# A change to a kernel

A Trainium2 kernel in raw Bass. Each change is traced through the code before it is run; then its result is given, and at the end why.

## The inputs

From the reference program:

~~~python
D_MODEL = 1024
BATCH = 1
SEQ = 2048
DEPTH = 2
GRID_W = 64
CTX_LEN = 256
N_EVEN = (DEPTH + 1) // 2
N_ODD = DEPTH // 2
EPS = 1e-6
GLA_HEADS = 4
GLA_DK = 64
GLA_DV = 128
GLA_GATE_RANK = 16
GLA_TAU = 16.0
GLA_CHUNK = 64
MLA_HEADS = 4
MLA_Q_RANK = 256
MLA_KV_RANK = 128
MLA_NOPE = 128
MLA_ROPE = 64
MLA_V = 128
ROPE_BASE = 10000.0
Q_BLOCK = 128
FOURIER_GROUPS = 4
FOURIER_GW = D_MODEL // FOURIER_GROUPS
D_FF = 2816
N_EXPERTS = 8
TOP_K = 2
D_FF_EXPERT = 3584
IN_SPLITS = (GLA_HEADS * GLA_DK, GLA_HEADS * GLA_DK, GLA_HEADS * GLA_DV, GLA_GATE_RANK, GLA_GATE_RANK,
             GLA_HEADS * GLA_DV, MLA_Q_RANK, MLA_KV_RANK, MLA_ROPE)
D_IN = (2 * GLA_HEADS * GLA_DK + 2 * GLA_HEADS * GLA_DV + 2 * GLA_GATE_RANK
        + MLA_Q_RANK + MLA_KV_RANK + MLA_ROPE)
MIX_WIDTH = GLA_HEADS * GLA_DV + MLA_HEADS * MLA_V
kernel_name = "hybrid_gla_mla_fnet_moe_dit"
~~~

The reference program's inputs, by name, type and shape:

~~~text
x: float32 [1, 2048, 1024]
c: float32 [1, 1024]
ctx: float32 [1, 256, 1024]
c_ctx: float32 [1024]
w_mod: float32 [2, 1024, 6144]
b_mod: float32 [2, 6144]
g_mix_pre: float32 [2, 1024]
g_mix_post: float32 [2, 1024]
g_ffn_pre: float32 [2, 1024]
g_ffn_post: float32 [2, 1024]
e_w_in: float32 [1, 1024, 2016]
e_w_gate_f: float32 [1, 16, 256]
e_b_gate_f: float32 [1, 256]
e_w_gate_b: float32 [1, 16, 256]
e_b_gate_b: float32 [1, 256]
e_gla_norm: float32 [1, 128]
e_q_norm: float32 [1, 256]
e_w_uq: float32 [1, 256, 768]
e_kv_norm: float32 [1, 128]
e_w_ukv: float32 [1, 128, 1024]
e_w_o: float32 [1, 1024, 1024]
e_w1: float32 [1, 1024, 2816]
e_w3: float32 [1, 1024, 2816]
e_w2: float32 [1, 2816, 1024]
o_w_o: float32 [1, 1024, 1024]
o_w_router: float32 [1, 1024, 8]
o_w1: float32 [1, 8, 1024, 3584]
o_w3: float32 [1, 8, 1024, 3584]
o_w2: float32 [1, 8, 3584, 1024]
~~~

## The kernel

This version passes the check below. Parts that the changes do not touch are left out, as marked.

~~~python
from contextlib import ExitStack
import numpy as np
import concourse.bass as bass
from concourse import mybir
F32 = mybir.dt.float32
U32 = mybir.dt.uint32
I32 = mybir.dt.int32
ALU = mybir.AluOpType
ACT = mybir.ActivationFunctionType
AXX = mybir.AxisListType.X
P = 128
BANK = 512
D = 1024
KD = D // P
# ... lines 15 to 41 left out
    def sbuf(self, name, shape, dt=F32):
        return self.ctx.enter_context(self.nc.sbuf_tensor(f"{self.name}_{name}", shape, dt))
    def psum(self, name, shape, dt=F32):
        return self.ctx.enter_context(self.nc.psum_tensor(f"{self.name}_{name}", shape, dt))
    def sem(self, name):
        handle = self.ctx.enter_context(self.nc.semaphore(f"{self.name}_{name}"))
        self.numbers.append(handle.num)
        return handle
# ... lines 50 to 53 left out
def enter(nc, cc, w_mod, b_mod, g_mix_pre, g_ffn_pre, g_mix_post, g_ffn_post, src, w, dst, ident_d, cols_d, gate_d):
    NB = 4
# ... lines 56 to 64 left out
    with ExitStack() as ctx:
        m = Memory(nc, ctx, "en")
        W = m.sbuf("w", [P, KD, D_IN])
        X = m.sbuf("x", [P, 2, D])
        XN = m.sbuf("xn", [P, 2, D])
        HT = m.sbuf("ht", [P, 2, KD, P])
# ... lines 71 to 78 left out
        ident = m.sbuf("ident", [P, P])
# ... lines 80 to 94 left out
        w_in = [m.sem(f"w_in{b}") for b in range(NB)]
# ... lines 96 to 106 left out
        wm = w_mod.rearrange("l (k p) n -> l k p n", p=P)
# ... lines 108 to 110 left out
        def _(sp):
            def chunk(c):
# ... lines 113 to 122 left out
                sp.dma_start(CH[:, c % RING], wm[l, k, :, q * WIDE:(q + 1) * WIDE]).then_inc(c_in[c % RING], 16)
            sp.dma_start(ident[:, :], ident_d).then_inc(small_in, 16)
# ... lines 125 to 134 left out
            for b, (a, z) in enumerate(blocks):
                sp.dma_start(W[:, :, a:z], wv[:, :, a:z]).then_inc(w_in[b], 16)
# ... lines 137 to 170 left out
        def _(pe):
            pe.wait_ge(small_in, 64)
            nc.tensor.transpose(psX[:, 0:2 * KD], cin[:, :], ident[0:2 * KD, 0:2 * KD])
            nc.tensor.transpose(psX[:, 2 * KD:6 * KD], vec[:, :], ident[0:4 * KD, 0:4 * KD]).then_inc(t_done, 1)
# ... lines 175 to 229 left out
            for n in range(NA):
                pe.wait_ge(ht_a, n + 1)
                pe.wait_ge(ht_v, n + 1)
                for b in range(NB):
                    if n == 0:
                        pe.wait_ge(w_in[b], 16)
# ... lines 236 to 244 left out
        def _(act):
# ... lines 246 to 264 left out
            def bank(n, b):
# ... lines 266 to 271 left out
                nc.scalar.activation(O[:, n % 2, a:z], psO[:, b, 0:z - a], ACT.Copy).then_inc(banks_a, 1)
            def row(grp):
# ... lines 274 to 277 left out
                nc.scalar.activation(RW[:, :], psM[:, :], ACT.Copy).then_inc(row_out, 1)
# ... lines 279 to 377 left out
def dense(nc, mix_d, w_o, x0_d, gate0, cols, w1, w3, w2, gate1, x1_d, x2_d, ident_d, HX, clear):
    F = w1.shape[2]
    FW = 2 * P
    FC = F // FW
    NB = SEQ // BANK
# ... lines 383 to 387 left out
    WRING = 3
# ... lines 389 to 396 left out
    with ExitStack() as ctx:
# ... lines 398 to 400 left out
        WR = m.sbuf("wr", [P, WRING, KD, FW])
# ... lines 402 to 406 left out
        ident = m.sbuf("ident", [P, P])
# ... lines 408 to 427 left out
        const_in, ident_in, g1_in, eps_set = (m.sem(n) for n in ("const_in", "ident_in", "g1_in", "eps_set"))
        wo_in = [m.sem(f"wo_in{h}") for h in range(2)]
        zero_set, cleared = m.sem("zero_set"), m.software_sem("cleared")
# ... lines 431 to 437 left out
        w_in = [m.sem(f"w_in{s}") for s in range(WRING)]
# ... lines 439 to 480 left out
        def _(sp):
# ... lines 482 to 493 left out
            def load_w(u):
# ... lines 495 to 498 left out
                sp.dma_start(WR[:, u % WRING], (w1v, w3v)[u % 2][u // 2 % FC]).then_inc(w_in[u % WRING], 16)
# ... lines 500 to 515 left out
            sp.dma_start(ident[:, :], ident_d).then_inc(ident_in, 16)
# ... lines 517 to 521 left out
            sp.dma_start(G[:, :], gate0.rearrange("(a n) -> a n", a=1).to_broadcast([P, D])).then_inc(const_in, 16)
            sp.dma_start(mod[:, :, :], cols).then_inc(const_in, 16)
# ... lines 524 to 562 left out
        def _(pe):
# ... lines 564 to 594 left out
            def up(u):
                n, w, s, p = u // 2, u % 2, u % WRING, u // 2 // FC
                def product(at, left, right, start=True):
                    for k in range(HK):
                        last = nc.tensor.matmul(PS[:, at, 0:HB], left[:, k], right[:, k], start=start and k == 0, stop=k == HK - 1, skip_group_check=not start)
                    last.then_inc(prod_done, 1)
                pe.wait_ge(w_in[s], 16 * (u // WRING + 1))
# ... lines 602 to 677 left out
        def _(act):
            act.wait_ge(eps_set, 1)
            def take_mix(n):
# ... lines 681 to 683 left out
                nc.scalar.activation(HM[n % 2][:, 4:8], PS[:, 1].rearrange("p (k n) -> p k n", k=4), ACT.Copy).then_inc(hm_a, 1)
# ... lines 685 to 697 left out
            def modulate(n):
                act.wait_ge(xt_done, n + 1)
                act.wait_ge(const_in, 32)
# ... lines 701 to 704 left out
            def keep(u):
# ... lines 706 to 711 left out
                nc.scalar.activation(TMP[:, w, 0], PS[:, u % 2, 0:HB], ACT.Copy).then_inc(q_done, 1)
# ... lines 713 to 761 left out
        def _(dve):
# ... lines 763 to 768 left out
            def add_x0(n):
                dve.wait_ge(root_o, n + 1)
                dve.wait_ge(const_in, 32)
# ... lines 772 to 915 left out
        def _(pool):
            pool.memset(ZERO[:, :], 0.0).then_inc(zero_set, 1)
            pool.wait_ge(zero_set, 1)
            def weight_sums(u):
                w, s = u % 2, u % WRING
                pool.wait_ge(w_in[s], 16 * (u // WRING + 1))
# ... lines 922 to 959 left out
            for n in range(N):
# ... lines 961 to 971 left out
                for t in range(4 * n, min(4 * n + 4, n_clear)):
                    for c in clear:
                        pool.dma_start(rows(c, t), ZERO[:, :]).then_inc(cleared, 16)
            pool.wait_ge(cleared, 16 * n_clear * len(clear))
def mla(nc, proj_d, q_norm, kv_norm, rope_tok, w_uqT, w_uq_rope, w_ukT, w_ukv, rope_feat, ident_d, mix_d, w2_d, wt_d):
# ... lines 977 to 986 left out
    NB = SEQ // BANK
# ... lines 988 to 992 left out
    PIECES = NE * FC
    PER_T = PIECES // NT
    with ExitStack() as ctx:
# ... lines 996 to 1009 left out
        ident = m.sbuf("ident", [P, P])
# ... lines 1011 to 1026 left out
        X = early[:, 0:XR * WX].rearrange("p (s n) -> p s n", s=XR)
# ... lines 1028 to 1036 left out
        key_in, const_in = m.sem("key_in"), m.sem("const_in")
# ... lines 1038 to 1060 left out
        def _(sp):
# ... lines 1062 to 1067 left out
            sp.dma_start(ident[:, :], ident_d).then_inc(first_in, 16)
# ... lines 1069 to 1076 left out
            sp.dma_start(WUR[:, :, :, :], w_uq_rope.rearrange("(k p) a n -> p k a n", p=P)).then_inc(const_in, 16)
            sp.dma_start(RF[:, :, :], rope_feat).then_inc(const_in, 16)
            sp.dma_start(WV[:, :], w_ukv.rearrange("c (h n) -> c h n", h=HEADS)[:, :, NOPE:NOPE + DV]).then_inc(const_in, 16)
# ... lines 1080 to 1123 left out
        def _(pe):
            pe.wait_ge(first_in, 48)
            def turn_keys(n):
# ... lines 1127 to 1131 left out
                for k in range(2):
                    nc.tensor.transpose(ps[:, 6 + s, k * P:(k + 1) * P], N[:, s, k * P:(k + 1) * P], ident[:, :])
                nc.tensor.transpose(ps[:, 6 + s, 2 * P:3 * P], ckv[:, n], ident[:, :])
                nc.tensor.transpose(ps[:, 6 + s, 3 * P:4 * P], RD[:, s].rearrange("p a n -> p (a n)"), ident[:, :]).then_inc(tr_done, 1)
# ... lines 1136 to 1169 left out
            pe.wait_ge(const_in, 48)
# ... lines 1171 to 1194 left out
            def turn(u, j):
# ... lines 1196 to 1201 left out
                for q in range(a, z):
                    last = nc.tensor.transpose(ps[:, 5 + k % 2, (q - a) * P:(q - a + 1) * P], PM[:, u % 2, q * P:(q + 1) * P], ident[:, :])
# ... lines 1204 to 1217 left out
            def lift(u):
                p = (u - 5) // 2
                if u % 2 == 0 or p < 0:
                    return
                pe.wait_ge(ol_out, p + 1)
                for i in range(2):
                    last = nc.tensor.matmul(psO[:, (2 + i) * P:(3 + i) * P], OL[:, i], WV[:, (2 * p + i) % HEADS], start=True, stop=True)
                last.then_inc(av_done, 1)
            pe.wait_ge(qp_out, NB * HEADS)
            pe.wait_ge(qr_both, 32 * NROPE)
            for u in range(NU + 4):
                if u < NU:
                    latent(u, 0)
                lift(u)
# ... lines 1232 to 1246 left out
        def _(act):
# ... lines 1248 to 1257 left out
            def take_keys(n):
# ... lines 1259 to 1261 left out
                for k in range(2):
                    nc.scalar.activation(cqT[:, k, n * P:(n + 1) * P], ps[:, 6 + n % 2, k * P:(k + 1) * P], ACT.Copy, scale=qn[:, k:k + 1])
                nc.scalar.activation(krT[:, n * P:(n + 1) * P], ps[:, 6 + n % 2, 3 * P:4 * P], ACT.Copy).then_inc(out_a, 1)
# ... lines 1265 to 1267 left out
            def take_query(n):
                b, h = n // HEADS, n % HEADS
                act.wait_ge(qp_done, n + 1)
                nc.scalar.activation(QPA[:, h, b * BANK:(b + 1) * BANK], ps[:, n % 2], ACT.Copy).then_inc(qp_out, 1)
# ... lines 1272 to 1275 left out
            for k in range(2):
                act.wait_ge(wq_done, k + 1)
                nc.scalar.activation(WQ[:, k].rearrange("p h n -> p (h n)"), ps[:, k], ACT.Copy).then_inc(wq_out, 1)
# ... lines 1279 to 1287 left out
            def finish(u):
# ... lines 1289 to 1292 left out
                nc.scalar.activation(OL[:, :, :].rearrange("p h n -> p (h n)"), psO[:, 0:2 * P], ACT.Copy).then_inc(ol_out, 1)
# ... lines 1294 to 1297 left out
                for i in range(2):
                    v = 2 * p + i
                    nc.scalar.activation(MX[:, v // HEADS % 2, v % HEADS * DV:(v % HEADS + 1) * DV], psO[:, (2 + i) * P:(3 + i) * P], ACT.Copy,
# ... lines 1301 to 1310 left out
        def _(dve):
# ... lines 1312 to 1354 left out
            dve.wait_ge(const_in, 48)
# ... lines 1356 to 1369 left out
            def invert(u):
                s = u % 2
                dve.wait_ge(exp_done, (u + 1) * NCH)
                nc.vector.reduce_sum(top[:, s, 2:3], stat[:, s, 1, 0:NCH], AXX).then_inc(sums, 1)
                dve.wait_ge(sums, u + 1)
                nc.vector.reciprocal(INV[:, u:u + 1], top[:, s, 2:3]).then_inc(inv_done, 1)
            for u in range(NU + 1):
# ... lines 1377 to 1381 left out
                if u < NU:
                    for c, (a, z) in enumerate(chunks):
                        dve.wait_ge(s_done, u * NCH + c + 1)
                        last = nc.vector.reduce_max(stat[:, s, 0, c:c + 1], ps[:, c, 0:z - a], AXX)
                    last.then_inc(c_max, 1)
                    dve.wait_ge(c_max, u + 1)
                    nc.vector.reduce_max(top[:, s, 0:1], stat[:, s, 0, 0:NCH], AXX).then_inc(h_max, 1)
# ... lines 1389 to 1393 left out
def gla(nc, proj_d, w_gate, b_gate, cum_d, rest_d, mask_d, ident_d, g, mix_d):
# ... lines 1395 to 1407 left out
    with ExitStack() as ctx:
        m = Memory(nc, ctx, "gl")
        X = m.sbuf("x", [P, 2, 2 * QK])
# ... lines 1411 to 1428 left out
        ident = m.sbuf("ident", [P, P])
# ... lines 1430 to 1438 left out
        first_in, const_in, gates_in, mask_in, gain_in = (m.sem(n) for n in ("first_in", "const_in", "gates_in", "mask_in", "gain_in"))
# ... lines 1440 to 1458 left out
        def _(sp):
            sp.dma_start(ident[:, :], ident_d).then_inc(first_in, 16)
# ... lines 1461 to 1465 left out
            for d in range(2):
                sp.dma_start(CUM[:, d], cum_d[d]).then_inc(const_in, 16)
                sp.dma_start(REST[:, d], rest_d[d]).then_inc(const_in, 16)
# ... lines 1469 to 1494 left out
        def _(pe):
            pe.wait_ge(first_in, 32)
            def low_rank(grp):
# ... lines 1498 to 1500 left out
                for q in range(GT):
                    last = nc.tensor.transpose(psZ[0:2 * RANK, q * P:(q + 1) * P], ZA[:, grp * GT + q], ident[:, :])
# ... lines 1503 to 1529 left out
            def transposes(t):
# ... lines 1531 to 1535 left out
                for h in range(HEADS):
                    nc.tensor.transpose(psT[:, 0, h * P:(h + 1) * P], ER[:, t % 2, 0, h * P:(h + 1) * P], ident[:, :])
                pe.wait_ge(k_scaled, t + 1)
                for h in range(HEADS):
                    last = nc.tensor.transpose(psT[:, 1, h * P:(h + 1) * P], EN[:, h * P:(h + 1) * P], ident[:, :])
# ... lines 1541 to 1577 left out
            pe.wait_ge(const_in, 64)
# ... lines 1579 to 1603 left out
        def _(act):
# ... lines 1605 to 1622 left out
            def take(t):
                act.wait_ge(ds_done, t + 1)
                b = slot_b(2 * t)
                nc.scalar.activation(S[0:C, 2 * t:2 * t + 2].rearrange("p c h v -> p c (h v)"), psS[0:C, :], ACT.Copy)
                nc.scalar.activation(S[C:P, b:b + 2].rearrange("p c h v -> p c (h v)"), psS[C:P, :], ACT.Copy).then_inc(ds_out, 1)
# ... lines 1628 to 1630 left out
            for t in range(NA):
# ... lines 1632 to 1636 left out
                if t >= NC:
                    act.wait_ge(o_done, lat(t))
                    nc.scalar.activation(O[:, t - NC], psS[:, 0], ACT.Copy).then_inc(o_out, 1)
# ... lines 1640 to 1779 left out
ROWS_A, ROWS_B, ROWS_C = 512, 512, 128
# ... lines 1781 to 1785 left out
def fourier(nc, HX, tw1_d, tw2_d, dft_d, alt_d, wa_d, wb_d, x_d, order_d, gate, cols_mix, cols, w_router, iota_d, tri_d, ones_d, rows_d, level_d, x_out, xs_d,
            POS, CT, RI, GG, ident_d):
    GR = 4
    Q = 8
    QW = D // Q
    HALF = BANK // 2
    BLOCKS = (ROWS_A, ROWS_B, ROWS_C)
# ... lines 1793 to 1810 stand in the diff
        mod = m.sbuf("mod", [P, 2, KD])
        modm = m.sbuf("modm", [P, 2, KD])
        ORD = m.sbuf("ord", [P, NT], U32)
        sign = m.sbuf("sign", [P, 2])
        stat = m.sbuf("stat", [P, 6, NT])
        eps = m.sbuf("eps", [P, 1])
        WR = m.sbuf("wr", [P, KD, NE])
        IO = m.sbuf("io", [P, NE])
        TRI = m.sbuf("tri", [P, P])
        ONE = m.sbuf("one", [P, P])
        L = m.sbuf("l", [P, 2, NE])
# ... lines 1822 to 1824 left out
        ON = m.sbuf("on", [P, 2, 2, 2, NE])
        M = m.sbuf("m", [P, 2, 2, NE])
        MS = m.sbuf("ms", [P, NT + 1, NE])
        TMP = m.sbuf("tmp", [P, 2, 2, NE])
        PF = m.sbuf("pf", [P, 2, 2])
        LV = m.sbuf("lv", [P, LEVEL_COLS])
        IOS = m.sbuf("ios", [P, NE])
        REACH = m.sbuf("reach", [P, NE + 1])
# ... lines 1833 to 1839 left out
        psA = m.psum("psA", [P, 2, BANK])
# ... lines 1841 to 1843 left out
        Y = [HX[:, 8 + i] for i in range(4)] + [E[:, i] for i in range(4)]
        YD = len(Y)
        X = [HX[:, 12 + i] for i in range(4)]
        HT = [HX[:, 2 + i].rearrange("p (k n) -> p k n", k=KD) for i in range(2)]
# ... lines 1848 to 1853 stand in the diff
        w_folded = m.sem("w_folded")
        f_done, f_out, mean_shifted = m.sem("f_done"), m.sem("f_out"), m.sem("mean_shifted")
        a_done, at_out, al_out = m.sem("a_done"), m.sem("at_out"), m.sem("al_out")
        u_done, v_done, v_out, y_made = (m.sem(n) for n in ("u_done", "v_done", "v_out", "y_made"))
# ... lines 1858 to 1861 left out
        route_in, l_done, routed, r_done, pos_made, step, total_done, gate_exp, counts_made, gap_made, reached, segs_done, edges_set, turned, past_set, list_done = (
            m.sem(n) for n in ("route_in", "l_done", "routed", "r_done", "pos_made", "step", "total_done", "gate_exp", "counts_made", "gap_made",
# ... lines 1864 to 1871 left out
        def _(sp):
            for r in range(2):
                sp.dma_start(TW[:, 4 * r:4 * r + 4], tw1_d[:, 4 * r:4 * r + 4]).then_inc(tw_in[r], 16)
            sp.dma_start(modm[:, :, :], cols_mix).then_inc(mod_in, 16)
# ... lines 1876 to 1882 stand in the diff
            sp.dma_start(G[:, :], gate.rearrange("(a n) -> a n", a=1).to_broadcast([P, D])).then_inc(const_in, 16)
            sp.dma_start(mod[:, :, :], cols).then_inc(const_in, 16)
            sp.dma_start(ORD[:, :], order_d).then_inc(const_in, 16)
            sp.dma_start(WR[:, :], w_router.rearrange("(k p) e -> p k e", p=P)).then_inc(route_in, 16)
            sp.dma_start(IO[:, :], iota_d.to_broadcast([P, NE])).then_inc(route_in, 16)
            sp.dma_start(TRI[:, :], tri_d).then_inc(route_in, 16)
            sp.dma_start(ONE[:, :], ones_d).then_inc(route_in, 16)
            sp.dma_start(RI[:, :], rows_d).then_inc(route_in, 16)
            sp.dma_start(LV[:, :], level_d).then_inc(route_in, 16)
# ... lines 1892 to 1899 left out
        def _(pool):
            pool.wait_ge(const_in, 96)
            pool.wait_ge(f_done, PA)
            def gather(o):
                for i in range(FIRST[o], FIRST[o + 1]):
# ... lines 1905 to 1909 left out
            def scatter(o):
                pool.wait_ge(pos_made, o + 1)
                for i in range(FIRST[o], FIRST[o + 1]):
# ... lines 1913 to 1927 left out
        def _(pe):
# ... lines 1929 to 1933 left out
            def transform(products, width):
# ... lines 1935 to 1937 left out
                for i, (h, w) in enumerate(products):
                    last = nc.tensor.matmul(psA[:, n % 2, 0:width], h, w, start=i == 0, stop=i == len(products) - 1)
# ... lines 1940 to 1942 left out
            def wait_free(n):
                kind = users[n]
                before = users[:n + 1].count(kind)
                pe.wait_ge({"f": f_out, "a": at_out, "l": al_out}[kind], before)
# ... lines 1947 to 1962 left out
            def channels(b):
                n_rows = BLOCKS[b]
# ... lines 1965 to 1972 left out
                for q in range(2 * GR):
                    n = bank()
                    wait_free(n - 2)
                    for k in range(2):
                        last = nc.tensor.matmul(psA[:, n % 2, 0:n_rows], DF[:, k, q % 2], PQ[:, q // 2 * 2 + k, q % 2, 0:n_rows],
                                                start=k == 0, stop=k == 1)
                    last.then_inc(a_done, 1)
# ... lines 1980 to 1987 stand in the diff
                b, t = TILES[o]
                rs, hs = slice(t * P, (t + 1) * P), slice(h * BANK, (h + 1) * BANK)
                if t == 0 and h == 0:
                    pe.wait_ge(at_out, 2 * GR * (b + 1))
                    pe.wait_ge(al_out, b + 1)
                if o:
                    pe.wait_ge(y_made, 2 * (o - 1) + h + 1)
                for g in range(GR):
                    last = nc.tensor.matmul(psU[:, h, 1], AT[:, 2 * g + 1, rs], WA[:, g, hs], start=g == 0, stop=g == GR - 1)
                last.then_inc(v_done, 1)
            def plus(o, h):
                b, t = TILES[o]
                rs, hs = slice(t * P, (t + 1) * P), slice(h * BANK, (h + 1) * BANK)
                for g in range(GR):
                    nc.tensor.matmul(psU[:, h, 0], AT[:, 2 * g, rs], WP[:, g, hs], start=g == 0, stop=False)
                nc.tensor.matmul(psU[:, h, 0], AL[:, rs], WM[:, hs], start=False, stop=True).then_inc(u_done, 1)
            def transposes(i):
# ... lines 2005 to 2008 left out
                for k in range(KD):
                    last = nc.tensor.transpose(psT[:, k // 4, k % 4 * P:(k % 4 + 1) * P], Y[i % YD][:, k * P:(k + 1) * P], ident[:, :])
                last.then_inc(tr_done, 1)
            def logits(o):
                pe.wait_ge(ht_a, FIRST[o + 1])
                pe.wait_ge(ht_v, FIRST[o + 1])
# ... lines 2015 to 2024 stand in the diff
                if o:
                    pe.wait_ge(pos_made, o)
                for n, i in enumerate(range(FIRST[o], FIRST[o + 1])):
                    nc.tensor.matmul(psA[:, 1, n * NE:(n + 1) * NE], TRI[:, :], M[:, o % 2, n], start=True, stop=False)
                    last = nc.tensor.matmul(psA[:, 1, n * NE:(n + 1) * NE], ONE[:, :], MS[:, i], start=False, stop=True)
                last.then_inc(r_done, 1)
            def period(o):
                turn = list(range(FIRST[o - 1], FIRST[o])) if o else []
                minus(o, 0)
# ... lines 2034 to 2039 stand in the diff
                if turn:
                    transposes(turn[0])
                plus(o, 1)
# ... lines 2043 to 2046 left out
            pe.wait_ge(const_in, 96)
# ... lines 2048 to 2057 left out
            pe.wait_ge(f_out, PA + PB + PC)
            for o in range(4, 8):
                period(o)
            channels(2)
            period(8)
# ... lines 2063 to 2070 stand in the diff
            pe.wait_ge(reached, 1)
            for q in range(2 * NS):
                last = nc.tensor.matmul(psU[0:1, 1, 0, q * (NE + 1):(q + 1) * (NE + 1)], LV[0:LEVELS, 1 + q:2 + q], REACH[0:LEVELS, :],
                                        start=True, stop=True)
            last.then_inc(segs_done, 1)
            pe.wait_ge(edges_set, 1)
            nc.tensor.transpose(psU[0:SEGS, 0, 1, 0:1], PRE, ident[0:1, 0:1])
            nc.tensor.transpose(psU[0:SEGS, 0, 1, 1:2], DIF[:, :], ident[0:1, 0:1]).then_inc(turned, 1)
# ... lines 2079 to 2083 left out
        def _(act):
# ... lines 2085 to 2087 left out
            def take(ch, at, n_rows, bank):
                act.wait_ge(f_done, seen[0] + 1)
                seen[0] += 1
                nc.scalar.activation(PQ[:, ch, :, at:at + n_rows], psA[:, bank % 2, 0:2 * n_rows].rearrange("p (c n) -> p c n", c=2),
                                     ACT.Copy, scale=modm[:, 1, ch:ch + 1]).then_inc(f_out, 1)
            def low(b, bank):
# ... lines 2094 to 2106 stand in the diff
                    if i:
                        act.wait_ge(sq_y, i)
                        act.wait_ge(sq_x, max(0, FIRST[o]))
# ... lines 2110 to 2112 left out
                for i in range(FIRST[o], FIRST[o + 1]):
                    act.wait_ge(summed, i + 1)
                    nc.scalar.activation(junk, X[i % 4], ACT.Square, accum_out=stat[:, 3, i:i + 1]).then_inc(sq_x, 1)
                    act.wait_ge(sq_x, i + 1)
                    nc.scalar.activation(stat[:, 4, i:i + 1], stat[:, 3, i:i + 1], ACT.Sqrt, bias=eps[:, 0:1], scale=1.0 / D).then_inc(root_x, 1)
            def modulate(o):
# ... lines 2119 to 2125 stand in the diff
                    last.then_inc(ht_a, 1)
            bank = 0
            for ch in range(KD):
# ... lines 2129 to 2131 left out
            low(0, bank + 2 * GR)
            bank += 2 * GR + 1
            act.wait_ge(a_done, 2 * GR + 1)
# ... lines 2135 to 2138 left out
            for o in range(9):
# ... lines 2140 to 2143 left out
                if o == 3:
                    low(1, bank + 2 * GR)
                    bank += 2 * GR + 1
                    for ch in range(KD):
                        take(ch, 0, P, bank)
# ... lines 2149 to 2155 stand in the diff
        def _(dve):
            nc.vector.memset(eps[:, :], EPS).then_inc(set_up, 1)
            nc.vector.memset(sign[:, 0:1], 1.0).then_inc(set_up, 1)
# ... lines 2159 to 2164 stand in the diff
                ins.then_inc(fold, 1)
                done[0] += 1
            def settled(n):
                dve.wait_ge(fold, done[0] - n)
            def folds(q):
# ... lines 2170 to 2190 left out
                settled(0)
                then(nc.vector.scalar_tensor_tensor(h2[:, hi], h1[:, lo], half, h2[:, lo], ALU.mult, ALU.add))
                then(nc.vector.scalar_tensor_tensor(h3[:, hi], h0[:, hi], half, h3[:, lo], ALU.mult, ALU.add))
# ... lines 2194 to 2199 stand in the diff
                nc.vector.scalar_tensor_tensor(WP[:, :, :], WB, sign[:, 0:1], WA[:, :, :], ALU.mult, ALU.add).then_inc(w_folded, 1)
                dve.wait_ge(w_folded, 1)
                nc.vector.scalar_tensor_tensor(WA[:, :, :], WB, sign[:, 1:2], WA[:, :, :], ALU.mult, ALU.add).then_inc(w_folded, 1)
            def spectra(b, bank):
                for q in range(2 * GR):
                    dve.wait_ge(a_done, (2 * GR + 1) * b + q + 1)
                    if b and q == 0:
                        dve.wait_ge(u_done, 2 * (4, 8)[b - 1])
                    nc.vector.tensor_copy(AT[:, q, 0:BLOCKS[b]], psA[:, (bank + q) % 2, 0:BLOCKS[b]]).then_inc(at_out, 1)
            def combine(o, h):
                i = FIRST[o]
# ... lines 2211 to 2213 left out
                for n in range(i, FIRST[o + 1]):
# ... lines 2215 to 2220 left out
            def norms(o):
                for i in range(FIRST[o], FIRST[o + 1]):
# ... lines 2223 to 2229 left out
                for i in range(FIRST[o], FIRST[o + 1]):
                    dve.wait_ge(root_x, i + 1)
                    nc.vector.reciprocal(stat[:, 5, i:i + 1], stat[:, 4, i:i + 1]).then_inc(inv_x, 1)
                    dve.wait_ge(inv_x, i + 1)
                    dve.wait_ge(summed, i + 1)
                    nc.vector.tensor_scalar(Y[i % YD], X[i % 4], stat[:, 5, i:i + 1], None, ALU.mult).then_inc(normed, 1)
# ... lines 2236 to 2242 stand in the diff
                last.then_inc(ht_v, 1)
            steps = [0]
            def settle(ins):
                ins.then_inc(step, 1)
                steps[0] += 1
                dve.wait_ge(step, steps[0])
            def route(o):
# ... lines 2250 to 2256 stand in the diff
                for t, i in enumerate(tiles):
                    last = nc.vector.max_index(IX[:, t], TOP[:, i], L[:, t])
                settle(last)
                settle(nc.vector.tensor_copy(IF[:, 0:n, 0:2], IX[:, 0:n, 0:2]))
# ... lines 2261 to 2265 left out
                settle(last)
                settle(nc.vector.tensor_tensor(M[:, o % 2, 0:n], ON[:, o % 2, 0:n, 0], ON[:, o % 2, 0:n, 1], ALU.add))
                for t, i in enumerate(tiles):
                    last = nc.vector.tensor_tensor(MS[:, i + 1], MS[:, i], M[:, o % 2, t], ALU.add)
                    if t + 1 < n:
                        settle(last)
                last.then_inc(routed, 1)
                dve.wait_ge(routed, o + 1)
            def place(o):
                i, n = FIRST[o], FIRST[o + 1] - FIRST[o]
                dve.wait_ge(r_done, o + 1)
                for t in range(n):
                    for k in range(2):
                        last = nc.vector.tensor_tensor(TMP[:, t, k], ON[:, o % 2, t, k], psA[:, 1, t * NE:(t + 1) * NE], ALU.mult)
                settle(last)
                settle(nc.vector.reduce_sum(PF[:, 0:n], TMP[:, 0:n], AXX))
                nc.vector.tensor_copy(POS[:, :, i:i + n], PF[:, 0:n].rearrange("p t k -> p k t")).then_inc(pos_made, 1)
            def period(o):
                turn = list(range(FIRST[o - 1], FIRST[o])) if o else []
# ... lines 2285 to 2291 left out
                combine(o, 1)
                for i in turn[1:]:
                    modulate(i, o - 1)
# ... lines 2295 to 2301 stand in the diff
            dve.wait_ge(mod_in, 16)
            dve.wait_ge(f_out, PA + PB)
            mean = PQ[:, :, 0, ROWS_B // 2]
            nc.vector.scalar_tensor_tensor(mean, modm[:, 0], float(SEQ), mean, ALU.mult, ALU.add).then_inc(mean_shifted, 1)
            dve.wait_ge(route_in, 96)
            settle(nc.vector.memset(MS[:, 0], 0.0))
            settle(nc.vector.tensor_scalar(MS[0:1, 0], IO[0:1, :], float(SEQ), None, ALU.mult))
# ... lines 2309 to 2311 left out
            settle(nc.vector.memset(COD[:, :], 0.0))
            for o in range(9):
                period(o)
                if o == 3:
                    spectra(1, bank)
                    bank += 2 * GR + 1 + PC
# ... lines 2318 to 2321 left out
            for i in range(FIRST[8], FIRST[9]):
# ... lines 2323 to 2327 left out
            nc.vector.scalar_tensor_tensor(REACH[0:LEVELS, 0:NE], psU[0:LEVELS, 0, 0, 0:NE], LV[0:LEVELS, 0:1], IOS[0:LEVELS, :],
# ... lines 2329 to 2336 left out
            settle(nc.vector.reduce_sum(CN[:, :], SEG, AXX))
            nc.vector.tensor_copy(START[:, :, 0:NE], SEG[:, :, 0:NE])
            settle(nc.vector.tensor_scalar(START[:, :, NE], CN[:, :], 0.0, None, ALU.is_equal))
            for b, d in enumerate(SHIFTS):
                settle(nc.vector.tensor_tensor(RUN[:, (b + 1) % 2, PAD:], RUN[:, b % 2, PAD:], RUN[:, b % 2, PAD - d:PAD + SEGS + 1 - d], ALU.add))
            for t, h in enumerate(HALVES):
                last = nc.vector.scalar_tensor_tensor(CODE[:, t], PRE[:, t * (NE + 1):(t + 1) * (NE + 1)], -2.0 * h, FIRST_ROW[:, t], ALU.mult, ALU.add)
            settle(last)
            settle(nc.vector.tensor_tensor(CODE, CODE, TAKEN, ALU.add))
# ... lines 2346 to 2349 left out
            settle(nc.vector.tensor_copy(EDGE[:, :], psU[0:SEGS, 0, 1, 0:2]))
# ... lines 2351 to 2353 left out
            settle(nc.vector.scalar_tensor_tensor(JF[:, :], JOT, 2.0, halves, ALU.mult, ALU.mult))
# ... lines 2355 to 2358 left out
            settle(nc.vector.tensor_scalar(GG[:, 2], GG[:, 1], 1.0, None, ALU.add))
            dve.wait_ge(counts_made, 1)
NE = 8
# ... lines 2362 to 2367 left out
SEGS = NS * (NE + 1)
# ... lines 2369 to 2371 left out
ROWS_END = NE * SEQ + BANK
# ... lines 2373 to 2385 left out
def finish(nc, ys_d, POS, GK, x_d, order_d, gate, out):
    DEPTH = 6
    with ExitStack() as ctx:
        m = Memory(nc, ctx, "fi")
        Y = m.sbuf("y", [P, DEPTH, 2, D])
        X = m.sbuf("x", [P, DEPTH, D])
# ... lines 2392 to 2396 left out
        const_in, order_in, eps_set = m.sem("const_in"), m.sem("order_in"), m.sem("eps_set")
# ... lines 2398 to 2404 left out
        def _(sp):
            sp.dma_start(ORD[:, :], order_d).then_inc(order_in, 16)
            sp.dma_start(G[:, :], gate.rearrange("(a n) -> a n", a=1).to_broadcast([P, D])).then_inc(const_in, 16)
# ... lines 2408 to 2431 left out
        def _(act):
            act.wait_ge(eps_set, 1)
            def weigh(t):
                act.wait_ge(y_in[t % DEPTH], 32 * (t // DEPTH + 1))
                nc.scalar.activation(Y[:, t % DEPTH, 0], Y[:, t % DEPTH, 0], ACT.Copy, scale=GK[:, 0, t:t + 1]).then_inc(first, 1)
# ... lines 2437 to 2445 left out
        def _(dve):
            nc.vector.memset(eps[:, :], EPS).then_inc(eps_set, 1)
            dve.wait_ge(const_in, 16)
# ... lines 2449 to 2464 left out
def experts(nc, xs_d, cols, ident_d, w1, w3, w2, wt, CT, GG, GK, ys_d):
    F = w1.shape[2]
    FW = 2 * P
# ... lines 2468 to 2474 left out
    with ExitStack() as ctx:
# ... lines 2476 to 2478 left out
        X = m.sbuf("x", [P, TILES, D])
        ident = m.sbuf("ident", [P, P])
# ... lines 2481 to 2493 left out
        const_in, share, share_made = (m.sem(n) for n in ("const_in", "share", "share_made"))
# ... lines 2495 to 2528 left out
        def _(sp):
            sp.dma_start(ident[:, :], ident_d).then_inc(const_in, 16)
            sp.dma_start(mod[:, :, :], cols).then_inc(const_in, 16)
# ... lines 2532 to 2546 left out
            e = listed(sp, 1, 0, NE - 1)
# ... lines 2548 to 2551 left out
            for t, h in enumerate(HALVES):
                n, ahead = sized(sp, t)
                per, job = counts(h)
                with sp.Fori(0, n) as i:
                    j = sp.snap((i + ahead).with_bounds(min_val=0, max_val=JOBS))
                    e = listed(sp, 1, j, NE - 1)
# ... lines 2558 to 2583 left out
                    after = listed(sp, 1, sp.snap((j + 1).with_bounds(min_val=1, max_val=JOBS)), NE - 1)
# ... lines 2585 to 2684 left out
        def _(pe):
            pe.sem_inc(prod["p3"], 2)
            pe.wait_ge(const_in, 32)
            def half_turn(x, j):
# ... lines 2689 to 2695 left out
                for k in range(4):
                    last = nc.tensor.transpose(PS[:, bank, k * P:(k + 1) * P], X[:, t, (4 * c + k) * P:(4 * c + k + 1) * P], ident[:, :])
# ... lines 2698 to 2702 left out
            for t, h in enumerate(HALVES):
# ... lines 2704 to 2709 left out
                with pe.Fori(0, n) as i:
# ... lines 2711 to 2716 left out
                    def up(g, s, w, hooks):
                        W, u = (W1, W3)[w], g * 2 + w
                        def product(name, bank, left, right, start=True):
                            for k in range(HK):
                                last = nc.tensor.matmul(PS[:, bank, 0:h], left[:, k], right[k], start=start and k == 0, stop=k == HK - 1,
                                                        skip_group_check=not start)
# ... lines 2723 to 2747 left out
                    def lower(f, s, pair):
# ... lines 2749 to 2774 left out
                        for o, (cols_n, r0, rows_n, c0, width, place) in enumerate(parts, len(whole)):
                            at_o = bank(o)
                            for b in range(2):
                                for c in range(cols_n):
                                    last = nc.tensor.matmul(PS[c * rows_n:(c + 1) * rows_n, at_o, 0:width], A[:, b, r0:r0 + rows_n],
                                                            W2[:, s, b, c0 + c * width:c0 + (c + 1) * width],
                                                            start=b == 0, stop=b == 1, skip_group_check=cols_n > 1)
# ... lines 2782 to 2801 left out
        def _(act):
            act.wait_ge(const_in, 32)
# ... lines 2804 to 2813 left out
            for t, h in enumerate(HALVES):
                n, ahead = sized(act, t)
                with act.Fori(0, n) as i:
                    j = act.snap((i + ahead).with_bounds(min_val=0, max_val=JOBS))
                    other = act.snap(((j + 1) & 1).with_bounds(min_val=0, max_val=1))
                    def keep(g, w):
# ... lines 2820 to 2824 left out
                        nc.scalar.activation(TMP[:, w, 0, 0:h], PS[:, w, 0:h], ACT.Copy).then_inc(kept, 1)
# ... lines 2826 to 2850 left out
        def _(dve):
# ... lines 2852 to 2858 left out
            dve.wait_ge(const_in, 32)
# ... lines 2860 to 3006 left out
def build(nc, a, out):
# ... lines 3008 to 3016 left out
    xs, ys = scratch("xs", [(NE * NT + SPARE) * P, D]), scratch("ys", [(NE * NT + SPARE) * P, D])
    wt = nc.dram_tensor("wt", [NE, a["o_w2"].shape[1] // (2 * P), P, 4, BANK], F32).ap()
    ident = a["ident"]
    enter(nc, a["cc"], a["w_mod"], a["b_mod"], a["g_mix_pre"], a["g_ffn_pre"], a["g_mix_post"], a["g_ffn_post"], a["xall"], a["e_w_in"], proj,
          ident, cols, gate)
    gla(nc, proj, (a["e_w_gate_f"], a["e_w_gate_b"]), (a["e_b_gate_f"], a["e_b_gate_b"]), (a["cum_f"], a["cum_b"]),
        (a["rest_f"], a["rest_b"]), a["mask"], ident, a["e_gla_norm"], mix)
    mla(nc, proj, a["q_norm"], a["e_kv_norm"], a["rope_tok"], a["w_uqT"], a["w_uq_rope"], a["w_ukT"], a["e_w_ukv"], a["rope_feat"], ident,
        mix, a["o_w2"], wt)
    with ExitStack() as ctx:
# ... lines 3027 to 3030 left out
        with ExitStack() as inner:
            HX = Memory(nc, inner, "hx").sbuf("h", [P, NT, D])
            dense(nc, mix, a["e_w_o"], x[0], gate[0, 0], cols[0, 1, :, 0], a["e_w1"], a["e_w3"], a["e_w2"], gate[0, 1], x[1], x[2], ident, HX,
                  (xs, ys))
            fourier(nc, HX, a["tw1"], a["tw2"], a["dft"], a["alt"], a["w_fold_a"], a["w_fold_b"], x[2], a["order"], gate[1, 0],
                    cols[1, 0, :, 0], cols[1, 1, :, 0], a["o_w_router"], a["iota8"], a["tri"], a["ones"], a["rows"], a["level"], x[3], xs,
                    POS, CT, RI, GG, ident)
        experts(nc, xs, cols[1, 1, :, 0], ident, a["o_w1"], a["o_w3"], a["o_w2"], wt, CT, GG, GK, ys)
        finish(nc, ys, POS, GK, x[3], a["order"], gate[1, 1], x[4])
def constants():
    f = np.float32
    c = {"ident": np.eye(P, dtype=f), "iota8": np.arange(8, dtype=f)[None], "ones": np.ones((P, P), f),
         "tri": np.triu(np.ones((P, P), f), 1), }
    first = [e * SEQ for e in range(NE)] + [NE * SEQ]
# ... lines 3045 to 3051 left out
    level[:SEGS, 1 + 2 * NS] = np.diff(np.tile(np.arange(NE + 1) % NE, NS), prepend=0)
    level[:SEGS, 2 + 2 * NS] = np.diff(np.repeat(HALVES, NE + 1), prepend=0)
# ... lines 3054 to 3067 left out
    for d, upto, after in (("f", j <= i, j > i), ("b", j >= i, j < i)):
# ... lines 3069 to 3134 left out
~~~

## The check

Each version is built for the chip and then run in the instruction-level simulator with its race detector on. The run must end, and the outputs must be finite and agree with the reference within bounds. A version can fail by a data race, a semaphore race, a deadlock, NaN or inf, wrong values, a read of memory that it has not written, or a refusal by the build. The simulator fills memory that was never written with NaN and refuses most reads of bytes that still belong to an earlier tile.

## Change 1, to the kernel above

~~~diff
--- before.py
+++ after.py
@@ -1793,18 +1793,23 @@
     TILES = [(b, t) for b, n in enumerate(BLOCKS) for t in range(n // P)]
     MIRROR = [not (b == 1 and t >= 2) for b, t in TILES]
     FIRST = [sum(2 if r else 1 for r in MIRROR[:i]) for i in range(len(TILES) + 1)]
+    STRIP = P // GR
     with ExitStack() as ctx:
         m = Memory(nc, ctx, "fo")
         E = m.sbuf("e", [P, 4, D])
         TW = m.sbuf("tw", [P, 8, BANK])
         PQ = m.sbuf("pq", [P, KD, 2, BANK])
         AT = m.sbuf("at", [P, 2 * GR, BANK])
-        AL = m.sbuf("al", [GR, BANK])
+        AL = m.sbuf("al", [P, BANK])
         DF = m.sbuf("df", [P, 2, 2, P])
         ALT = m.sbuf("alt", [P, KD, GR])
         WA = m.sbuf("wa", [P, GR, D])
         WP = m.sbuf("wp", [P, GR, D])
-        WM = m.sbuf("wm", [GR, D])
+        WM = m.sbuf("wm", [P, D])
+        ALT32 = m.sbuf("alt32", [P, KD, STRIP])
+        WR32 = m.sbuf("wr32", [P, KD, STRIP])
+        LT = m.sbuf("lt", [P, 2, P])
+        SEL = m.sbuf("sel", [P, NE])
         VS = m.sbuf("vs", [P, 2, BANK])
         G = m.sbuf("g", [P, D])
         ident = m.sbuf("ident", [P, P])
@@ -1848,6 +1853,7 @@
         junk = HX[:, 4]
         WB = AT[:, :, :].rearrange("p (g h) n -> p g (h n)", h=2)
         PRE = RUN[:, len(SHIFTS) % 2, PAD:PAD + SEGS]
+        lt_done, lt_out, alt_made, wr_made, strips_clear, cleared = (m.sem(n) for n in ("lt_done", "lt_out", "alt_made", "wr_made", "strips_clear", "cleared"))
         w_in, const_in, tw2_in, set_up = (m.sem(n) for n in ("w_in", "const_in", "tw2_in", "set_up"))
         tw_in = [m.sem(f"tw_in{r}") for r in range(2)]
         fold, mod_in = m.sem("fold"), m.sem("mod_in")
@@ -1876,7 +1882,8 @@
             sp.wait_ge(tw_in[1], 16)
             sp.dma_start(WA[:, :, :], wa_d).then_inc(w_in, 16)
             sp.dma_start(WB, wb_d).then_inc(w_in, 16)
-            sp.dma_start(WM[:, :], wb_d[0]).then_inc(w_in, 16)
+            sp.wait_ge(strips_clear, 1)
+            sp.dma_start(WM[:, :].rearrange("(g s) n -> g s n", s=STRIP)[:, 0], wb_d[0]).then_inc(w_in, 16)
             sp.dma_start(DF[:, :, :, :], dft_d).then_inc(const_in, 16)
             sp.dma_start(ALT[:, :, :], alt_d).then_inc(const_in, 16)
             sp.dma_start(ident[:, :], ident_d).then_inc(const_in, 16)
@@ -1980,8 +1987,13 @@
                     users.append("a")
                 n = bank()
                 wait_free(n - 2)
-                for k in range(KD):
-                    last = nc.tensor.matmul(psA[0:GR, n % 2, 0:n_rows], ALT[:, k], PQ[:, k, 0, 0:n_rows], start=k == 0, stop=k == KD - 1)
+                if b == 0:
+                    pe.wait_ge(alt_made, 1)
+                for h in range(2):
+                    for g in range(GR):
+                        k = 2 * g + h
+                        last = nc.tensor.matmul(psA[g * STRIP:(g + 1) * STRIP, n % 2, 0:n_rows], ALT32[:, k], PQ[:, k, 0, 0:n_rows],
+                                                start=h == 0, stop=h == 1, skip_group_check=True)
                 last.then_inc(a_done, 1)
                 users.append("l")
             def minus(o, h):
@@ -2015,10 +2027,17 @@
                 if o:
                     pe.wait_ge(routed, o)
                 if o == 0:
-                    pe.wait_ge(route_in, 96)
+                    pe.wait_ge(wr_made, 2)
                 for n, i in enumerate(range(FIRST[o], FIRST[o + 1])):
                     for k in range(KD):
-                        last = nc.tensor.matmul(psA[:, 0, n * NE:(n + 1) * NE], HT[i % 2][:, k], WR[:, k], start=k == 0, stop=k == KD - 1)
+                        g, h = k % 4, k // 4
+                        last = nc.tensor.matmul(psA[g * STRIP:(g + 1) * STRIP, 0, n * P:(n + 1) * P], WR32[:, k], HT[i % 2][:, k],
+                                                start=h == 0, stop=h == 1, skip_group_check=True)
+                last.then_inc(lt_done, 1)
+            def collect(o):
+                pe.wait_ge(lt_out, o + 1)
+                for n in range(FIRST[o + 1] - FIRST[o]):
+                    last = nc.tensor.matmul(psA[:, 0, (2 + n) * P:(2 + n) * P + NE], LT[:, n], SEL[:, :], start=True, stop=True)
                 last.then_inc(l_done, 1)
             def ranks(o):
                 pe.wait_ge(routed, o + 1)
@@ -2034,6 +2053,8 @@
                 if o >= 2:
                     logits(o - 2)
                 plus(o, 0)
+                if o >= 2:
+                    collect(o - 2)
                 minus(o, 1)
                 if o >= 2:
                     ranks(o - 2)
@@ -2063,8 +2084,10 @@
             logits(7)
             for i in range(FIRST[8], FIRST[9]):
                 transposes(i)
+            collect(7)
             ranks(7)
             logits(8)
+            collect(8)
             pe.wait_ge(routed, 9)
             nc.tensor.matmul(psU[:, 0, 0, 0:NE], ONE[:, :], MS[:, NT], start=True, stop=True).then_inc(total_done, 1)
             ranks(8)
@@ -2094,13 +2117,21 @@
                 act.wait_ge(a_done, (2 * GR + 1) * (b + 1))
                 if b:
                     act.wait_ge(u_done, 2 * (4, 8)[b - 1])
-                nc.scalar.activation(AL[:, 0:BLOCKS[b]], psA[0:GR, bank % 2, 0:BLOCKS[b]], ACT.Copy).then_inc(al_out, 1)
+                nc.scalar.activation(AL[:, 0:BLOCKS[b]], psA[:, bank % 2, 0:BLOCKS[b]], ACT.Copy).then_inc(al_out, 1)
             def minus(o):
                 for h in range(2):
                     act.wait_ge(v_done, 2 * o + h + 1)
                     if o:
                         act.wait_ge(y_made, 2 * (o - 1) + h + 1)
                     nc.scalar.activation(VS[:, h], psU[:, h, 1], ACT.Copy).then_inc(v_out, 1)
+                    if h == 0 and o >= 2:
+                        lift(o - 2)
+            def lift(o):
+                n = FIRST[o + 1] - FIRST[o]
+                act.wait_ge(lt_done, o + 1)
+                if o:
+                    act.wait_ge(l_done, o)
+                nc.scalar.activation(LT[:, 0:n], psA[:, 0, 0:n * P].rearrange("p (t n) -> p t n", t=n), ACT.Copy).then_inc(lt_out, 1)
             def norms(o):
                 for i in range(FIRST[o], FIRST[o + 1]):
                     act.wait_ge(y_made, 2 * o + 2)
@@ -2119,7 +2150,7 @@
                 for i in range(FIRST[o], FIRST[o + 1]):
                     act.wait_ge(tr_done, i + 1)
                     if o:
-                        act.wait_ge(l_done, o)
+                        act.wait_ge(lt_done, o)
                     for k in range(4, 8):
                         last = nc.scalar.activation(HT[i % 2][:, k], psT[:, 1, (k - 4) * P:(k - 3) * P], ACT.Identity,
                                                     bias=mod[:, 0, k:k + 1], scale=mod[:, 1, k:k + 1])
@@ -2149,7 +2180,9 @@
                         bank += 1
                 if o == 7:
                     low(2, bank + 2 * GR)
+            lift(7)
             modulate(8)
+            lift(8)
             act.wait_ge(gap_made, 1)
             nc.scalar.activation(GG[:, 1], GG[:, 0], ACT.Exp).then_inc(gate_exp, 1)
         @block.vector
@@ -2159,6 +2192,7 @@
             nc.vector.memset(sign[:, 1:2], -1.0).then_inc(set_up, 1)
             dve.wait_ge(set_up, 3)
             nc.vector.memset(sign[0:1, :], 0.0).then_inc(set_up, 1)
+            nc.vector.memset(WM[:, :], 0.0).then_inc(strips_clear, 1)
             half = 0.5 ** 0.5
             done = [0]
             def then(ins):
@@ -2194,6 +2228,17 @@
                 settled(0)
                 then(nc.vector.scalar_tensor_tensor(h2[:, lo], h1[:, lo], -half, h2[:, lo], ALU.mult, ALU.add))
                 then(nc.vector.scalar_tensor_tensor(h3[:, lo], h0[:, hi], -half, h3[:, lo], ALU.mult, ALU.add))
+            def strips():
+                nc.vector.memset(ALT32[:, :, :], 0.0).then_inc(cleared, 1)
+                nc.vector.memset(WR32[:, :, :], 0.0).then_inc(cleared, 1)
+                dve.wait_ge(const_in, 96)
+                dve.wait_ge(cleared, 2)
+                for g in range(GR):
+                    last = nc.vector.tensor_copy(ALT32[:, 2 * g:2 * g + 2, 0], ALT[:, 2 * g:2 * g + 2, g])
+                last.then_inc(alt_made, 1)
+                nc.vector.reduce_sum(SEL[:, :], ident[:, :].rearrange("p (g c) -> p c g", c=STRIP)[:, 0:NE], AXX).then_inc(wr_made, 1)
+                dve.wait_ge(route_in, 96)
+                nc.vector.tensor_copy(WR32[:, :, 0:NE], WR[:, :, :]).then_inc(wr_made, 1)
             def weights():
                 dve.wait_ge(w_in, 48)
                 dve.wait_ge(set_up, 4)
@@ -2236,7 +2281,7 @@
             def modulate(i, o):
                 dve.wait_ge(tr_done, i + 1)
                 if o:
-                    dve.wait_ge(l_done, o)
+                    dve.wait_ge(lt_done, o)
                 for k in range(4):
                     last = nc.vector.tensor_scalar(HT[i % 2][:, k], psT[:, 0, k * P:(k + 1) * P], mod[:, 1, k:k + 1],
                                                    mod[:, 0, k:k + 1], ALU.mult, ALU.add)
@@ -2250,7 +2295,7 @@
                 tiles = list(range(FIRST[o], FIRST[o + 1]))
                 n = len(tiles)
                 dve.wait_ge(l_done, o + 1)
-                settle(nc.vector.tensor_copy(L[:, 0:n], psA[:, 0, 0:n * NE].rearrange("p (t e) -> p t e", t=n)))
+                settle(nc.vector.tensor_copy(L[:, 0:n], psA[:, 0, 2 * P:(2 + n) * P].rearrange("p (t e) -> p t e", t=n)[:, :, 0:NE]))
                 for t, i in enumerate(tiles):
                     last = nc.vector.max(TOP[:, i], L[:, t])
                 settle(last)
@@ -2295,7 +2340,7 @@
             for q in range(Q):
                 folds(q)
             weights()
-            dve.wait_ge(const_in, 96)
+            strips()
             bank = PA
             spectra(0, bank)
             bank += 2 * GR + 1 + PB
~~~

### Trace

1. The diff, hunk by hunk.
- Sizes: `STRIP` = 32. `AL` and `WM` grow from 4 to 128 partitions. `ALT32`, `WR32`, `LT` and `SEL` are new.
- Six new semaphores.
- SP: the `WM` load waits for `strips_clear` and writes every 32nd partition.
- `channels`: the alternating product uses four column strips of `psA`.
- `logits`: transposed partial logits go to four strips of `psA` bank 0. The new `collect` sums them into columns from 256.
- PE `period` and tail: calls of `collect`.
- ACT: a full `AL` copy, `lift` inside `minus`, HT guards on `lt_done`, and two tail lifts.
- DVE: a memset of `WM`, `strips()`, the `lt_done` guard, the new `L` source, and the `const_in` wait moved into `strips`.

2. `WM`. DVE runs `nc.vector.memset(WM[:, :], 0.0).then_inc(strips_clear, 1)` after `set_up` reaches 3. Those three increments come from DVE's own first memsets. SP waits for 1 and then loads. The view `"(g s) n -> g s n", s=STRIP` indexed `[:, 0]` leaves partitions 0, 32, 64 and 96 in dim 0, so no later dimension steps partitions. The four rows match `wb_d[0]`, which formerly filled a 4-row tile. The increments of `w_in` still total 48, and `weights()` waits for 48. Could SP's new wait close a cycle? The memset precedes the folds and waits for nothing from the later SP loads, so no.

3. `ALT32`. Both memsets increment `cleared`, and `dve.wait_ge(cleared, 2)` precedes the copies. For g=0 the copy fills k=0,1 in column 0 from `ALT[:, 0:2, 0]`; for g=3 it fills k=6,7 from column 3. All 32 columns of each k are therefore written. `const_in` reaches 96 from six loads (DF, ALT, ident, G, mod, ORD), so waiting for 96 means that all have landed.

4. The strip product. For h=0 the strips g=0..3 use k=0,2,4,6 with `start=True`; for h=1 they use k=1,3,5,7 with `start=False`. Does one strip's start wipe another's sum? The Trainium skill's PSUM page gives the zero region as bank times written 32-partition quadrants, and each output is exactly one quadrant. It also allows different column tiles into one bank. The bits survive. Row 32g receives channel chunks 2g and 2g+1. Equality with the old eight-k sum requires `ALT[:, k, g]` to be zero when g is not k//2. The constant's construction is left out, but `GR` groups of 256 channels over two 128-row chunks fit that form, as does `DF` with `q // 2 * 2 + k`.

5. Use of `AL`. ACT copies all 128 partitions, all written by the four strips. Rows other than 32g are products with zeros. In `plus`, K is now 128, and the extra rows of both `AL` and `WM` are finite zeros. `low(1)` still waits for `u_done` 8 before overwriting `AL`. The number of `a_done` increments per block stays 9.

6. The start on DVE. PE waits for `alt_made` in `channels(0)`. `strips()` runs before `spectra(0, bank)`, and PE's earlier 'a' banks need `at_out` from that call. DVE reaches it after `const_in` 96 and `route_in` 96. The printed SP stretch has no wait between the WM load and the six route loads, so both counts arrive. `alt_made` then precedes `spectra`.

7. `SEL` and `WR32`. The ident view has shape [128, 32, 4], cut to [128, 8, 4]. Summing over g gives 1 where p mod 32 equals the expert index, at p = e, 32+e, 64+e and 96+e. The `WR32` copy writes columns 0:8 after the clear and after `route_in` 96. PE waits for `wr_made` 2, so both increments are needed.

8. `logits`. Tile n=0: k=0..3 start the strips and k=4..7 add to strips 0..3. The columns are 0:128. Tile n=1 uses 128:256; its starts clear bits of finished sums, not data. `collect` takes `LT[:, n]` as stationary [128, 128 tokens] and `SEL` [128, 8] as moving, and gives token by expert at columns 256:264 and 384:392. DVE reads `2 * P:(2 + n) * P` reshaped and cut to 0:NE, which are exactly those bytes.

9. Bank 0 ownership over a middle trip, o=5 (group 3). PE's `logits(3)` waits for `routed` 3, so DVE has left the bank after group 2; `collect(2)` earlier waited for `lt_out` 3, so ACT has left it too. ACT reads after `lt_done` 4. PE's `collect(3)` writes after `lt_out` 4. DVE reads after `l_done` 4. PE, ACT and DVE take the bank in turn, so no collision arises. The first trip, `logits(0)` in period 2, omits `routed`; `minus(0, 0)` earlier waited for `at_out` 8 and `al_out` 1, which drains block 0, and PE's wait for `f_out` `PA + PB` ahead of period 0 covers the transforms that used the bank after it.

10. Block changes. After period 3, `ranks(1)` has waited for `routed` 2, so bank 0 is free of routing reads before `channels(1)`. Before `logits(2)` in period 4, `minus(4, 0)` waits for `at_out` 16 and `al_out` 2. Period 8 does the same with 24 and 3.

11. `LT` and `HT` reuse. `lift(o)` waits for `l_done` o, so `collect(o-1)` has read `LT`. `modulate(o)` waits for `lt_done` o: `logits(o-1)` is the last reader of `HT`, because `collect` reads only `LT`. The weaker guard is sufficient.

12. Cycle inside a period, o=5. PE: `minus(5,0)`, `logits(3)`, `plus(5,0)`, `collect(3)`, `minus(5,1)`. ACT: after `v_done` 11 it copies VS half 0, lifts group 3 on `lt_done` 4, then waits for `v_done` 12. The lift comes before the wait for the half that PE issues after `collect`, so there is no cycle. DVE's combine half 0 needs `plus(5,0)`, which precedes `collect`.

13. Tail. Groups have FIRST = 0,2,4,6,8,10,12,13,14,16. PE: `logits(7)`, `transposes(14)`, `transposes(15)`, `collect(7)`. `psT` holds one tile over two banks, so tile 15 has to follow both engines' `modulate` of tile 14. ACT is sound: `lift(7)` needs only `logits(7)`, then `modulate(8)`. On DVE the question is whether `route(7)`, which now needs `collect(7)`, stands before the modulate loop over `range(FIRST[8], FIRST[9])`. If it did, DVE would wait for `collect(7)` while PE waited for DVE's tile 14. The deciding lines around that loop and the waits in `transposes` are left out. The printed lines neither show that order nor exclude it.

14. The end. After `collect(7)` and `ranks(7)`, `logits(8)` waits for `routed` 8 and `ht_a`/`ht_v` 16. `lift(8)` waits for `lt_done` 9 and `l_done` 8, then `collect(8)` follows. The `psU` total still waits for `routed` 9.

15. Space. `AL` and `WM` already reserved their bytes on every partition. Growth is 1024+1024+1024+32 = 3104 bytes, and the full total cannot be formed. The large printed tiles (HX 64, E 16, TW 16, PQ 32, AT 16, WA 16, WP 16 KiB and smaller ones) reach about 199 KiB, short of the usable 208.

16. Weighing. No printed line gives a fault. The riskiest new access is ACT's read of `psA` bank 0 between two PE writers, closed by `act.wait_ge(lt_done, o + 1)` and `pe.wait_ge(lt_out, o + 1)`. The remaining risk is the tail position of `collect(7)`, a possible deadlock that depends on unseen DVE order. The forecast is a pass, with deadlock as the alternative.

Verdict before the run: it passes the check (chance of passing: 62 in 100).

### Result

The version was refused by the build.

~~~text
AssertionError: Cannot rearrange SBTensorHandle or PSumTensorHandle across different partitions
  line 3177, in kernel: build(nc, aps, out)
  line 3080, in build: fourier(nc, HX, a["tw1"], a["tw2"], a["dft"], a["alt"], a["w_fold_a"], a["w_fold_b"], x[2], a["order"], gate[1, 0],
  line 1877, in fourier: @block.sync
  line 1886, in _: sp.dma_start(WM[:, :].rearrange("(g s) n -> g s n", s=STRIP)[:, 0], wb_d[0]).then_inc(w_in, 16)
~~~

## Trying a fix

The message stops in SP's block at the `WM` load: the rearrange `"(g s) n -> g s n"` splits the partition axis of an SBUF tensor into g and s, and the library refuses, as the message puts it, to rearrange an `SBTensorHandle` or `PSumTensorHandle` across different partitions. Change 1 set this off when `WM` grew from `[GR, D]` to `[P, D]`, so its four rows had to land on partitions 0, 32, 64 and 96. Step 2 judged the view after `[:, 0]`, but the refusal comes at the rearrange, before that index. A repair can reach the four partitions through plain slices: one load of `[1, D]` for each g, from `wb_d[0:1, g]`. With `WA` and `WB` that makes six increments of 16, so the printed wait in `weights()` must count 96, not 48. The other new SBUF and PSUM rearranges keep `p` whole and need nothing.

~~~diff
--- before.py
+++ after.py
@@ -1884,5 +1884,6 @@
             sp.dma_start(WB, wb_d).then_inc(w_in, 16)
             sp.wait_ge(strips_clear, 1)
-            sp.dma_start(WM[:, :].rearrange("(g s) n -> g s n", s=STRIP)[:, 0], wb_d[0]).then_inc(w_in, 16)
+            for g in range(GR):
+                sp.dma_start(WM[g * STRIP:g * STRIP + 1, :], wb_d[0:1, g]).then_inc(w_in, 16)
             sp.dma_start(DF[:, :, :, :], dft_d).then_inc(const_in, 16)
             sp.dma_start(ALT[:, :, :], alt_d).then_inc(const_in, 16)
@@ -2241,5 +2242,5 @@
                 nc.vector.tensor_copy(WR32[:, :, 0:NE], WR[:, :, :]).then_inc(wr_made, 1)
             def weights():
-                dve.wait_ge(w_in, 48)
+                dve.wait_ge(w_in, 96)
                 dve.wait_ge(set_up, 4)
                 nc.vector.scalar_tensor_tensor(WP[:, :, :], WB, sign[:, 0:1], WA[:, :, :], ALU.mult, ALU.add).then_inc(w_folded, 1)
~~~

Each destination is now a one-partition slice, with no regrouping, and receives the same row of `wb_d[0]` as before. The count closes: 16 for `WA`, 16 for `WB` and 64 for `WM` give 96. A left-out wait on `w_in` that still says 48 would be too early. The greater risk is the tail that the refusal hid: if DVE routes group 7 before its last modulate loop, `collect(7)` behind `transposes(15)` deadlocks. A pass is still somewhat likelier. Chance of passing: 56 in 100.

The patched version deadlocked.

~~~text
DeadlockException: Deadlock detected!
simulate(): machine quiescent with 29 timeline(s) still parked — deadlock:
  core 0 I-25345: parked on SemWait { wait: SyncWait { sync_type: semaphore, id: 237, ant_name: Some("fo_pos_made"), wait_mode: sem_ge_imm, wait_value: Some(8), wait_reg: None }, receive_overhead_ns: 8 }
  core 0 I-26207: parked on DeviceAcquire { device: Engine { engine: PE, component: WAIT_STAGE }, role: OTHER, parts: DeviceParts { mask: 65535, mode: 0 } }
  core 0 I-26207: parked on SemWait { wait: SyncWait { sync_type: semaphore, id: 149, ant_name: Some("fo_ht_v"), wait_mode: sem_ge_imm, wait_value: Some(15), wait_reg: None }, receive_overhead_ns: 29 }
  core 0 I-26208: parked on DeviceAcquire { device: Engine { engine: PE, component: WAIT_STAGE }, role: OTHER, parts: DeviceParts { mask: 65535, mode: 0 } }
[cut]
~~~

### A second try, on top of the first

The first fault is gone: the build accepts the `WM` loads, and the run now shows a deadlock that the refusal hid. PE is parked on `fo_ht_v` for 15, the wait before `transposes(15)` that guards `psT` against DVE's `modulate` of tile 14. Another instruction, likely Pool's scatter, waits for `fo_pos_made` 8. The rest is cut. Step 13 named this case: change 1 put `collect(7)` after both tail transposes, yet it alone brings `l_done` to 8, which `route(7)` needs. DVE likely routes group 7 before its loop over tiles 14 and 15, in left-out lines, so DVE waits for `collect(7)` and PE for DVE. A repair has to issue `collect(7)` before `transposes(15)`. Placing it directly after `logits(7)` serves, since it needs only `lt_out` 8 from `lift(7)`, which stands before `modulate(8)`.

~~~diff
--- before.py
+++ after.py
@@ -2084,7 +2084,7 @@
             period(8)
             logits(7)
+            collect(7)
             for i in range(FIRST[8], FIRST[9]):
                 transposes(i)
-            collect(7)
             ranks(7)
             logits(8)
~~~

PE raises `lt_done` to 8, ACT's `lift(7)` raises `lt_out` to 8, and `collect(7)` then frees `route(7)` before any tail transpose is needed. `lift(7)` waits only for `lt_done` 8 and `l_done` 7, so no new cycle arises. `ranks(7)` keeps its place, and `logits(8)` still waits for `routed` 8. No count or byte changes. What remains is a race or wrong value that the deadlock hid, though nearly the whole kernel ran before it. Chance of passing: 84 in 100.

The patched version passed the check.

The run confirms both patches together: the build accepts the loads and the tail completes. The order of `route(7)` and DVE's last `modulate` loop was a guess at left-out lines. If it is right, "A repair has to issue `collect(7)` before `transposes(15)`" is too strict, since DVE could instead run `route(7)` after its modulate of tile 14. The patched version was not run on a chip. Both faults are cured, with no part of the change given up. "nearly the whole kernel ran before it" is false: `experts` and `finish` come after `fourier`. The count of 96 was not tested alone.

## Why change 1 failed

The builder refuses a `rearrange` that regroups an `SBTensorHandle` or `PSumTensorHandle` across partitions, whatever index follows; the rule comes from its assertion. The old load took the whole four-row tile and needed no view.

The second fault is one of queue order. PE issues in program order, so whatever another engine needs from PE before it can release a PE wait has to stand ahead of that wait. The deadlock run shows PE held at 15 on `fo_ht_v`, with `collect(7)` queued behind that wait. Before the change `logits(7)` itself raised `l_done` to 8, ahead of both tail transposes, so `route(7)` could finish wherever DVE had it. The change moved that increment into `collect(7)`, behind them. The patched version puts it ahead again, and its pass bears the cause out, though DVE's order in the tail stands in left-out lines.

On a chip. The build refuses this version, so no program exists and nothing reaches a chip.

The trace in hindsight. Step 2 went wrong: it says the view "leaves partitions 0, 32, 64 and 96 in dim 0, so no later dimension steps partitions". It judged the pattern after the index and assumed that the intermediate view could be built. The printed code gave a warning: tiles are split only along free dimensions, as in `"p (g h) n -> p g (h n)"`, whereas `"(k p) a n -> p k a n"` is applied to the DRAM operand `w_uq_rope`. That contrast called for a check of the builder.

Step 16 is false where it says "No printed line gives a fault": the refused `WM` load is a printed line of the diff.

Step 13 found the second fault and left it open, and the deadlock run confirmed the danger. The printed lines could not settle DVE's order, but moving `collect(7)` up to `logits(7)` is safe in either order, so the doubt pointed to a placement that needed no unseen line.

To carry over. In raw Bass, check every `rearrange` of an SBUF or PSUM tile before its index is applied: the builder refuses one that regroups it across partitions. When a change moves a semaphore increment to a later instruction of an in-order queue, look for waits in between that the waiting engine has to release, above all in the tail, where the order differs from the steady period.
